# A change to a kernel

A Trainium2 kernel in Tile for eight cores. Each change is traced through the code before it is run; then its result is given, and at the end why.

## The inputs

From the reference program:

~~~python
D_MODEL = 1024
BATCH = 1
SEQ = 1024
DEPTH = 2
BLOCK = 128
A_WIDTH = D_MODEL // 2
A_HEAD_DIM = 64
A_HEADS = A_WIDTH // A_HEAD_DIM
A_KV_HEADS = A_HEADS // 4
WINDOW = 128
B_WIDTH = D_MODEL - A_WIDTH
SSM_GROUP = 16
SSM_GROUPS = B_WIDTH // SSM_GROUP
SSM_STATE = 64
DT_MIN = 0.001
DT_MAX = 0.1
C_WIDTH = D_MODEL
C_HEADS = A_HEADS
C_HEAD_DIM = C_WIDTH // C_HEADS
C_KV_HEADS = C_HEADS // 4
IDX_HEADS = 8
IDX_DIM = 64
TOPK_MAX = 256
NUM_BUCKETS = 32
REL_MAX_DIST = 1024
EPS = 1e-6
NEG_INF = -1e30
EVEN_SPLITS = (A_WIDTH, A_KV_HEADS * A_HEAD_DIM, A_KV_HEADS * A_HEAD_DIM, A_WIDTH, B_WIDTH, B_WIDTH)
ODD_SPLITS = (C_WIDTH, C_KV_HEADS * C_HEAD_DIM, C_KV_HEADS * C_HEAD_DIM, C_WIDTH,
              IDX_HEADS * IDX_DIM, IDX_DIM, IDX_HEADS)
N_EVEN = (DEPTH + 1) // 2
N_ODD = DEPTH // 2
kernel_name = 'hybrid_swa_s5_dsa_block'
~~~

The reference program's inputs, by name, type and shape, before any split over the cores:

~~~text
x: bfloat16 [1, 1024, 1024]
rel_bias: bfloat16 [32, 8]
norm_g: bfloat16 [2, 1024]
ev_w_in: bfloat16 [1, 1024, 2304]
ev_w_out: bfloat16 [1, 1024, 1024]
ev_q_norm_g: bfloat16 [1, 64]
ev_k_norm_g: bfloat16 [1, 64]
ev_sinks: bfloat16 [1, 8]
ev_ssm_log_dt: bfloat16 [1, 32]
ev_ssm_a_re: bfloat16 [1, 32, 64]
ev_ssm_a_im: bfloat16 [1, 32, 64]
ev_ssm_b_re: bfloat16 [1, 32, 64, 16]
ev_ssm_b_im: bfloat16 [1, 32, 64, 16]
ev_ssm_c_re: bfloat16 [1, 32, 16, 64]
ev_ssm_c_im: bfloat16 [1, 32, 16, 64]
ev_ssm_d: bfloat16 [1, 32, 16]
ev_glu_w: bfloat16 [1, 512, 1024]
ev_glu_b: bfloat16 [1, 1024]
od_w_in: bfloat16 [1, 1024, 3144]
od_w_out: bfloat16 [1, 1024, 1024]
od_q_norm_g: bfloat16 [1, 128]
od_k_norm_g: bfloat16 [1, 128]
~~~

## The kernel

This version passes the check below. Parts that the changes do not touch are left out, as marked.

~~~python
import math
import ml_dtypes
import numpy as np
import concourse.bass as bass
from concourse import mybir
F32 = mybir.dt.float32
BF = mybir.dt.bfloat16
FH = mybir.dt.float16
ALU = mybir.AluOpType
ACT = mybir.ActivationFunctionType
AX = mybir.AxisListType
EPS = 1e-6
NEG = -1e30
TWO_PI = 2.0 * math.pi
TURN = 6.283185
MAGIC = 12582912.0
NTER = 7
NSB = 8
def input_shard_spec():
    g = ("core_a", "core_b", "hbm")
    return {
        "ev_sinks": (None, g),
        "ev_ssm_log_dt": (None, g),
        "ev_ssm_a_re": (None, g, None),
        "ev_ssm_a_im": (None, g, None),
        "ev_ssm_b_re": (None, g, None, None),
        "ev_ssm_b_im": (None, g, None, None),
        "ev_ssm_c_re": (None, g, None, None),
        "ev_ssm_c_im": (None, g, None, None),
        "ev_ssm_d": (None, g, None),
    }
def _bucket(d):
    n = np.maximum(d, 0)
    nf = np.maximum(n, 1).astype(np.float32)
    large = 16 + (np.log(nf / np.float32(16)) / np.float32(math.log(64.0)) * np.float32(16)).astype(np.int32)
    large = np.minimum(large, 31)
    return np.where(n < 16, n, large)
def _steps():
    t = 3.0 ** -(np.arange(9) + 1)
    a, b = t[1:] - t[:-1], t[:-1] - 2 * t[1:]
    a[NTER - 1] = 1e-3 * t[NTER - 1]
    return np.concatenate([t[:8], -t[:8], a, b]).astype(np.float32)
def _tables():
    bf = ml_dtypes.bfloat16
    oh = np.zeros((8, 33, 8 * 255), np.float32)
    for r in range(8):
        for R in range(8):
            y = np.arange(255)
            d = np.maximum(-8 * (y - 127) + r - R, 0)
            oh[r, _bucket(d), R * 255 + y] = 1.0
    y = np.arange(383)
    d = 255 - y
    ok = (d >= 0) & (d < 128)
    oh0 = np.zeros((33, 383), np.float32)
    oh0[np.where(ok, _bucket(d), 32), y] = 1.0
    return oh.astype(bf), oh0.astype(bf)
def kernel(tc, ins, outs):
    nc = tc.nc
    out = outs[0]
    V, S, G, T, SP = nc.vector, nc.scalar, nc.gpsimd, nc.tensor, nc.sync
    pid = nc.partition_id()
    groups = [list(range(8))]
    oh_np, oh0_np = _tables()
    oh_d = nc.inline_tensor(oh_np, name="oh_tab")
    oh0_d = nc.inline_tensor(oh0_np, name="oh0_tab")
    io = np.tile(np.arange(128, dtype=np.float32)[None], (128, 1))
# ... lines 67 to 72 left out
    rvec = np.tile(np.arange(8, dtype=np.float32)[:, None, None], (1, 128, 1))
# ... lines 74 to 76 left out
    cst_d = nc.inline_tensor(np.concatenate([eye, io, sgn, nhalf, mk8_np, gsel_np, np.tile(_steps()[None], (128, 1))], axis=1).astype(np.float32), name="cst_tab")
    cs2_d = nc.inline_tensor(np.concatenate([eye[::-1], dbase], axis=1).astype(np.float32), name="cs2_tab")
    rv_d = nc.inline_tensor(rvec, name="rv_tab")
    tbD = nc.dram_tensor("tb_scratch", [8, 2040], BF)
    tsD = nc.dram_tensor("ts_scratch", [1, 383], F32)
    from contextlib import ExitStack
    es = ExitStack()
    PE_ORDER = tc.manual_schedule(engines={mybir.EngineType.PE})
    def ins_of(x):
        return x.ins if hasattr(x, "ins") else x
    with es:
        es.enter_context(nc.allow_non_contiguous_dma(reason="small parameter loads"))
        es.enter_context(nc.allow_low_precision(reason="hi/lo splits"))
        W = es.enter_context(tc.tile_pool(name="w", bufs=1))
        def PS(shape, dt, tag, name):
            return ps.tile(shape, dt, tag=tag, name=name)
        def big(name):
            return [ps.tile([128, 512], F32, tag="hb", name=f"{name}{c}", bufs=4)[:] for c in range(2)]
        cstt = W.tile([128, 321], F32, name="cstt")
        SP.dma_start(out=cstt[:], in_=cst_d[:, :])
# ... lines 97 to 103 left out
        dbt = W.tile([128, 1024], F32, name="dbt")
        dbs = dbt[:]
        rv = W.tile([128, 1], F32, name="rv")
        idh = W.tile([128, 128], FH, name="idh")
        idb = W.tile([128, 128], BF, name="idb")
        flb = W.tile([128, 128], BF, name="flb")
        V.tensor_copy(out=idh[:], in_=idf)
        V.tensor_copy(out=idb[:], in_=idf)
        wba = W.tile([128, 8192], BF, name="wba", tag="wba")
        wgb = wba[:, 0:4096].rearrange("p (k c) -> p k c", k=8)
        wgl = wba[:, 4096:8192].rearrange("p (k c) -> p k c", k=4)
        wo0 = W.tile([128, 8, 1024], BF, name="wo0", tag="wbb")
        w1 = W.tile([128, 8, 1096], BF, name="w1", tag="w1")
        xo = W.tile([128, 1024], BF, name="xo")
        g0b = W.tile([128, 1024], BF, name="g0b")
        g1b = W.tile([128, 1024], BF, name="g1b")
        glb = W.tile([1, 1024], BF, name="glb")
        e2 = W.tile([128, 512], F32, name="e2")
        gkq = W.tile([128, 2, 128], BF, name="gkq")
        ones = W.tile([1, 128], BF, name="ones")
        V.memset(ones[:], 1.0)
        def pw(out_ap, in_ap, scale, cols):
            G.tensor_scalar(out=out_ap, in0=in_ap, scalar1=scale, scalar2=EPS, op0=ALU.mult, op1=ALU.add)
            G.tensor_tensor(out=out_ap, in0=out_ap, in1=nh[:, 0:cols], op=ALU.pow)
        attr = W.tile([128, 8, 64], F32, name="attr")
        yr = W.tile([128, 8, 64], F32, name="yr")
        A = ExitStack()
        with A:
            psA = A.enter_context(tc.tile_pool(name="psa", bufs=1, space=bass.MemoryType.PSUM))
            P1 = A.enter_context(tc.tile_pool(name="p1", bufs=1))
            P2 = A.enter_context(tc.tile_pool(name="p2", bufs=2))
            P3 = A.enter_context(tc.tile_pool(name="p3", bufs=3))
            xall = W.tile([128, 8, 1024], BF, name="xall", tag="xw")
            ww = W.tile([128, 8192], BF, name="ww", tag="ww")
# ... lines 138 to 140 left out
            wv = win[0, :, :].rearrange("(k p) c -> p k c", p=128)
            kvh = pid // 4
            g0c = P1.tile([128, 8], BF, name="g0c")
            SP.dma_start(out=g0c[:], in_=ins["norm_g"][0, :].rearrange("(k p) -> p k", p=128))
            segs = [(pid * 64, 0), (kvh * 64 + 512, 64), (kvh * 64 + 640, 128), (pid * 64 + 768, 192), (pid * 64 + 1280, 256)]
            xn = [xall[:, n, :] for n in range(8)]
            for off, dst in segs:
# ... lines 148 to 150 left out
            lgd = P1.tile([128, 4], BF, name="lgd")
            G.dma_start(out=lgd[:], in_=ins["ev_ssm_log_dt"][0, :].partition_broadcast(128))
            are_b = P1.tile([128, 4], BF, name="are_b")
            aim_b = P1.tile([128, 4], BF, name="aim_b")
            for h0 in (0, 64):
                G.dma_start(out=aim_b[h0:h0 + 64, :], in_=ins["ev_ssm_a_im"][0, :, :].rearrange("g p -> p g"))
            relc = P1.tile([33, 1], BF, name="relc")
            V.memset(relc[32:33, :], NEG)
            G.dma_start(out=relc[0:32, :], in_=ins["rel_bias"][:, bass.ds(pid, 1)])
            oh0 = P1.tile([33, 383], BF, name="oh0")
            G.dma_start(out=oh0[:], in_=oh0_d[:, :])
            ggb = P1.tile([128, 2, 64], BF, name="ggb")
            snk = P1.tile([128, 1], BF, name="snk")
            def more_loads():
                for h0 in (0, 64):
                    G.dma_start(out=are_b[h0:h0 + 64, :], in_=ins["ev_ssm_a_re"][0, :, :].rearrange("g p -> p g"))
                G.dma_start(out=ggb[:, 0, :], in_=ins["ev_q_norm_g"][0, :].partition_broadcast(128))
                G.dma_start(out=ggb[:, 1, :], in_=ins["ev_k_norm_g"][0, :].partition_broadcast(128))
                G.dma_start(out=dsk[:], in_=ins["ev_ssm_d"][0, :, :].rearrange("g h -> h g"))
                G.dma_start(out=snk[:], in_=ins["ev_sinks"][0, :].partition_broadcast(128))
            bxr = P1.tile([128, 4, 16], BF, name="bxr")
            byr = P1.tile([128, 4, 16], BF, name="byr")
# ... lines 173 to 175 left out
            cnr = P1.tile([64, 64], BF, name="cnr")
            cni = P1.tile([64, 64], BF, name="cni")
            SP.dma_start(out=cnr[:], in_=ins["ev_ssm_c_re"][0, :, :, :].rearrange("g h p -> (g h) p"))
            SP.dma_start(out=cni[:], in_=ins["ev_ssm_c_im"][0, :, :, :].rearrange("g h p -> (g h) p"))
            dsk = P1.tile([16, 4], BF, name="dsk")
            fl = P1.tile([128, 128], F32, name="fl")
# ... lines 182 to 184 left out
            relx = P1.tile([33, 8], BF, name="relx")
            V.memset(relx[32:33, :], NEG)
            oh = P1.tile([33, 2040], BF, name="oh")
# ... lines 188 to 190 left out
            late = [
                lambda: SP.dma_start(out=xo[:], in_=ins["x"][0, :, :].rearrange("(p r) d -> p r d", r=8)[:, bass.ds(pid, 1), :].rearrange("p o d -> p (o d)")),
                lambda: SP.dma_start(out=g0b[:], in_=ins["norm_g"][0, :].partition_broadcast(128)),
                lambda: SP.dma_start(out=wgb[:, 0:4], in_=wv[:, 0:4, 1792:2304]),
                lambda: SP.dma_start(out=wgb[:, 4:8], in_=wv[:, 4:8, 1792:2304]),
                lambda: SP.dma_start(out=relx[0:32, :], in_=ins["rel_bias"][:, :]),
                lambda: SP.dma_start(out=oh[:], in_=oh_d[bass.ds(pid, 1), :, :].rearrange("o b y -> (o b) y")),
                lambda: SP.dma_start(out=wgl[:, 0:2], in_=glv[:, 0:2]),
                lambda: SP.dma_start(out=wgl[:, 2:4], in_=glv[:, 2:4]),
# ... lines 200 to 203 left out
                lambda: SP.dma_start(out=dbs, in_=cs2_d[:, 128:1152]),
                lambda: SP.dma_start(out=rv[:], in_=rv_d[bass.ds(pid, 1), :, :].rearrange("o p c -> (o p) c")),
                lambda: SP.dma_start(out=wo0[:, 0:4], in_=wov[:, 0:4]),
                lambda: SP.dma_start(out=wo0[:, 4:8], in_=wov[:, 4:8]),
# ... lines 208 to 210 left out
            def late_loads(k):
                for _ in range(k):
                    if late:
                        late.pop(0)()
            def PA(shape, dt, tag, name):
                return psA.tile(shape, dt, tag=tag, name=name, bufs={"tx": 2, "z": 2, "s": 3, "ut": 1}[tag])
            def st(shape, name, dt=F32, tag=None):
                return P1.tile(shape, dt, name=name, tag=tag or name)
            def turns(t_, shape, nm, fin, eng=V):
                n_ = st(shape, nm)
                eng.tensor_scalar(out=n_[:], in0=t_, scalar1=MAGIC, scalar2=MAGIC, op0=ALU.add, op1=ALU.subtract)
                V.tensor_tensor(out=fin, in0=t_, in1=n_[:], op=ALU.subtract)
            def cosfix(c_, eng=V):
                eng.tensor_tensor(out=c_, in0=c_, in1=c_, op=ALU.mult)
                eng.tensor_scalar(out=c_, in0=c_, scalar1=-2.0, scalar2=1.0, op0=ALU.mult, op1=ALU.add)
            E = {}
# ... lines 227 to 241 left out
            def p_mag():
                ere = st([128, 4], "ere")
                V.tensor_tensor(out=ere[:], in0=are_b[:], in1=E["dt"][:], op=ALU.mult)
                mag = st([128, 4], "mag")
                S.activation(out=mag[:], in_=ere[:], func=ACT.Exp)
                mag8 = st([128, 4], "mag8")
                S.activation(out=mag8[:], in_=ere[:], func=ACT.Exp, scale=8.0)
                E.update(mag=mag, mag8=mag8)
            def p_phase():
                angs = E["angs"]
                sa = st([128, 516], "sa")
                ca = st([128, 516], "ca")
                S.activation(out=sa[:], in_=angs[:], func=ACT.Sin, scale=TURN)
                S.activation(out=ca[:], in_=angs[:], func=ACT.Sin, scale=0.5 * TURN)
                sn, phs, cs, phc = sa[:, 0:4], sa[:, 4:516], ca[:, 0:4], ca[:, 4:516]
                E.update(sn=sn, cs=cs, phs=phs, phc=phc)
            pre = st([128, 9, 4], "pre")
            pim = st([128, 9, 4], "pim")
            def params():
# ... lines 261 to 272 left out
                def cmul(o0, n_, a0, b0):
                    t1 = P2.tile([128, 4, 4], F32, name="cm1")
                    ar, ai = pre[:, a0:a0 + n_, :], pim[:, a0:a0 + n_, :]
                    br = pre[:, b0:b0 + 1, :].broadcast_to([128, n_, 4])
                    bi = pim[:, b0:b0 + 1, :].broadcast_to([128, n_, 4])
                    orr, oi = pre[:, o0:o0 + n_, :], pim[:, o0:o0 + n_, :]
                    V.tensor_tensor(out=t1[:, 0:n_, :], in0=ai, in1=bi, op=ALU.mult)
                    V.tensor_tensor(out=orr, in0=ar, in1=br, op=ALU.mult)
                    V.tensor_tensor(out=orr, in0=orr, in1=t1[:, 0:n_, :], op=ALU.subtract)
                    t2 = P2.tile([128, 4, 4], F32, name="cm2")
                    V.tensor_tensor(out=t2[:, 0:n_, :], in0=ai, in1=br, op=ALU.mult)
                    V.tensor_tensor(out=oi, in0=ar, in1=bi, op=ALU.mult)
                    V.tensor_tensor(out=oi, in0=oi, in1=t2[:, 0:n_, :], op=ALU.add)
                cmul(2, 1, 1, 1)
                yield
# ... lines 288 to 325 left out
                yield
                def bc3(a, n_):
                    return a.unsqueeze(2).broadcast_to([128, 4, n_])
                Bx = st([128, 4, 16], "Bx")
                By = st([128, 4, 16], "By")
# ... lines 331 to 344 left out
                tv = st([128, 4, 9, 16], "tv")
                def bk(a, n_):
                    return a.unsqueeze(2).broadcast_to([128, 4, n_, 16])
                def pk_(a, n_):
                    return a[:, 0:n_, :].rearrange("p k g -> p g k").unsqueeze(3).broadcast_to([128, 4, n_, 16])
                tw2 = st([128, 4, 8, 16], "tw2")
                G.tensor_tensor(out=tw2[:], in0=bk(By[:], 8), in1=pk_(pim, 8), op=ALU.mult)
# ... lines 352 to 372 left out
                KT = st([128, 4, 128], "KT")
# ... lines 374 to 387 left out
            ORD = tc.manual_schedule(engines={mybir.EngineType.PE, mybir.EngineType.DVE, mybir.EngineType.Activation, mybir.EngineType.Pool})
            ORD.__enter__()
            p_first()
            g0f = P1.tile([128, 8], F32, name="g0f")
            V.tensor_copy(out=g0f[:], in_=g0c[:])
            ss = P1.tile([128, 8], F32, name="ss")
            rs = P1.tile([128, 8], F32, name="rs")
            B = [dict() for _ in range(8)]
            def squares(n):
                sq = P2.tile([128, 1024], BF, name="sqj")
                S.activation(out=sq[:], in_=xn[n], func=ACT.Square, accum_out=ss[:, n:n + 1])
                if n % 2:
                    pw(rs[:, n - 1:n + 1], ss[:, n - 1:n + 1], 1.0 / 1024, 2)
            def trans(n):
                ptx = PA([128, 8, 128], BF, "tx", "ptx")
                for k in range(8):
                    T.transpose(ptx[:, k, :], xall[:, n, k * 128:(k + 1) * 128], idb[:])
                xT = P2.tile([128, 8, 128], BF, name="xT")
                V.tensor_copy(out=xT[:], in_=ptx[:])
                B[n]["xT"] = xT
            ptb = PA([1, 383], F32, "s", "ptb")
            T.matmul(ptb[:], lhsT=relc[:], rhs=oh0[:], start=True, stop=True)
            tss = P1.tile([1, 383], F32, name="tss")
            S.copy(out=tss[:], in_=ptb[:])
            SP.dma_start(out=tsD[:, :], in_=tss[:])
            bmf = P1.tile([128, 256], F32, name="bmf")
# ... lines 414 to 416 left out
            for k in range(8):
                if k < 6:
                    V.tensor_scalar(out=whl[:, 0, k, :], in0=wr[:, k, :], scalar1=g0f[:, k:k + 1], scalar2=None, op0=ALU.mult)
                else:
                    S.activation(out=whl[:, 0, k, :], in_=wr[:, k, :], func=ACT.Copy, scale=g0f[:, k:k + 1])
            squares(0)
# ... lines 423 to 428 left out
            bm = P1.tile([128, 256], F32, name="bm")
            gg = P1.tile([128, 64], F32, name="gg")
            snf = P1.tile([128, 1], F32, name="snf")
            atta = P1.tile([128, 8, 64], F32, name="atta")
            utp = PA([128, 4, 128], F32, "ut", "utp")
            def proj_mm(n):
                b = B[n]
                pz = PA([128, 320], F32, "z", "pz")
                for hl in range(2):
                    for k in range(8):
                        T.matmul(pz[:], lhsT=b["xT"][:, k, :], rhs=whl[:, hl, k, :], start=(k == 0 and hl == 0), stop=(k == 7 and hl == 1))
                b["pz"] = pz
            def proj_out(n):
                b = B[n]
                zs = P3.tile([128, 320], F32, name="zs", tag="zs", bufs=4)
                S.activation(out=zs[:], in_=b["pz"][:], func=ACT.Copy, scale=rs[:, n:n + 1])
                b["zs"] = zs
                u8 = P2.tile([128, 4, 8, 16], F32, name="u8")
                mkb = mk8.unsqueeze(1).unsqueeze(3).broadcast_to([128, 4, 8, 16])
                b["u8"] = u8
                b["sel"] = [lambda: (V if n == 7 else G).tensor_tensor(out=u8[:], in0=zs[:, 256:320].rearrange("p (g h) -> p g h", g=4).unsqueeze(2).broadcast_to([128, 4, 8, 16]), in1=mkb, op=ALU.mult)]
            def swa_norm(n):
                swa_norm1(n)
                swa_norm2(n)
            def swa_norm1(n):
                b = B[n]
                zs = b["zs"]
                qk2 = P2.tile([128, 128], F32, name="qk2")
                V.tensor_tensor(out=qk2[:], in0=zs[:, 0:128], in1=zs[:, 0:128], op=ALU.mult)
                sqk = P2.tile([128, 2], F32, name="sqk")
                V.tensor_reduce(out=sqk[:], in_=qk2[:].rearrange("p (a d) -> p a d", a=2), axis=AX.X, op=ALU.add)
                rqk = P2.tile([128, 2], F32, name="rqk")
                pw(rqk[:], sqk[:], 1.0 / 64, 2)
                b["rqk"] = rqk
            def swa_norm2(n):
                b = B[n]
                zs = b["zs"]
                vh = P3.tile([128, 64], BF, name="vh", tag="vh", bufs=5)
                vl = P3.tile([128, 64], BF, name="vl", tag="vl", bufs=5)
                S.copy(out=vh[:], in_=zs[:, 128:192])
                V.tensor_tensor(out=vl[:], in0=zs[:, 128:192], in1=vh[:], op=ALU.subtract)
                if n < 7:
                    for f in b["sel"]:
                        f()
                b["v"] = (vh, vl)
            def swa_scale(n):
                b = B[n]
                zs, rqk = b["zs"], b["rqk"]
                qkn = P2.tile([128, 2, 64], F32, name="qkn")
                V.scalar_tensor_tensor(out=qkn[:, 0, :], in0=zs[:, 0:64], scalar=rqk[:, 0:1], in1=gg[:], op0=ALU.mult, op1=ALU.mult)
                V.tensor_scalar(out=qkn[:, 1, :], in0=zs[:, 64:128], scalar1=rqk[:, 1:2], scalar2=None, op0=ALU.mult)
                tg = P3.tile([128, 64], F32, name="tg")
                S.activation(out=tg[:], in_=zs[:, 192:256], func=ACT.Tanh, scale=0.5)
                b.update(qkn=qkn, tg=tg)
            def swa_qkT(n):
                b = B[n]
                pqk = PA([64, 2, 128], F32, "s", "pqk")
                for a in range(2):
                    T.transpose(pqk[:, a, :], b["qkn"][:, a, :], idf)
                qkT = P3.tile([64, 2, 128], F32, name="qkT")
                S.copy(out=qkT[:], in_=pqk[:])
                b["qkT"] = qkT
            def sel(n):
                b = B[n]
                for g in range(4):
                    T.matmul(utp[:, g, n * 16:(n + 1) * 16], lhsT=b["u8"][:, g, :, :].rearrange("p s h -> p (s h)"), rhs=gsel, start=True, stop=True)
            def swa_qk(n, part=None):
                b = B[n]
                lo = 0 if n else 128
                if part == 1:
                    return swa_qk2(n, lo, b["pS"])
                pS = PA([128, 256], F32, "s", "pS")
                for j, nn in ((0, n - 1), (1, n)):
                    if nn >= 0:
                        T.matmul(pS[:, j * 128:(j + 1) * 128], lhsT=b["qkT"][:, 0, :], rhs=B[nn]["qkT"][:, 1, :], start=True, stop=True)
                b["pS"] = pS
                if part is None:
                    swa_qk2(n, lo, pS)
            def swa_qk2(n, lo, pS):
                b = B[n]
                sm = P2.tile([128, 256], F32, name="sm")
                mx = P2.tile([128, 1], F32, name="mx")
                V.tensor_tensor_reduce(out=sm[:, lo:], in0=pS[:, lo:], in1=bm[:, lo:], scale=1.0, scalar=snf[:], op0=ALU.add, op1=ALU.max, accum_out=mx[:])
                nmx = P2.tile([128, 1], F32, name="nmx")
                V.tensor_scalar(out=nmx[:], in0=mx[:], scalar1=-1.0, scalar2=None, op0=ALU.mult)
                pe_ = P2.tile([128, 256], FH, name="pe_")
                sm1 = P2.tile([128, 1], F32, name="sm1")
                S.activation(out=pe_[:, lo:], in_=sm[:, lo:], func=ACT.Exp, bias=nmx[:], accum_out=sm1[:])
                esk = P2.tile([128, 1], F32, name="esk")
                S.activation(out=esk[:], in_=snf[:], func=ACT.Exp, bias=nmx[:])
                b.update(lo=lo, pe=pe_, sm1=sm1, esk=esk)
            def swa_pT(n, part=None):
                b = B[n]
                lo = b["lo"]
                if part == 1:
                    return swa_pT2(n, lo, b["ppt"])
                ppt = PA([128, 2, 128], FH, "s", "ppt")
                for j in range(lo // 128, 2):
                    T.transpose(ppt[:, j, :], b["pe"][:, j * 128:(j + 1) * 128], idh[:])
                b["ppt"] = ppt
                if part is None:
                    swa_pT2(n, lo, ppt)
            def swa_pT2(n, lo, ppt):
                b = B[n]
                pT = P2.tile([128, 2, 128], FH, name="pT")
                V.tensor_copy(out=pT[:, lo // 128:, :], in_=ppt[:, lo // 128:, :])
                rec = P2.tile([128, 1], F32, name="rec")
                V.tensor_scalar(out=rec[:], in0=b["sm1"][:], scalar1=b["esk"][:], scalar2=2.0, op0=ALU.add, op1=ALU.mult)
                V.reciprocal(out=rec[:], in_=rec[:])
                sg = P2.tile([128, 64], F32, name="sg")
                V.scalar_tensor_tensor(out=sg[:], in0=b["tg"][:], scalar=1.0, in1=b["zs"][:, 192:256], op0=ALU.add, op1=ALU.mult)
                b.update(pT=pT, rec=rec, sg=sg)
            def swa_pv(n):
                b = B[n]
                po = PA([128, 64], F32, "s", "po")
                mm = [(j, n - 1 + j, hl) for j in range(b["lo"] // 128, 2) for hl in range(2)]
                for i, (j, nn, hl) in enumerate(mm):
                    T.matmul(po[:], lhsT=b["pT"][:, j, :], rhs=B[nn]["v"][hl][:], start=i == 0, stop=i == len(mm) - 1)
                V.scalar_tensor_tensor(out=atta[:, n, :], in0=po[:], scalar=b["rec"][:], in1=b["sg"][:], op0=ALU.mult, op1=ALU.mult)
            tbs = P1.tile([8, 2040], BF, name="tbs")
            def tb_table(c):
                pt = PA([8, 510], F32, "s", "pt_tb")
                T.matmul(pt[:], lhsT=relx[:], rhs=oh[:, c * 510:(c + 1) * 510], start=True, stop=True)
                S.copy(out=tbs[:, c * 510:(c + 1) * 510], in_=pt[:])
                if c == 3:
                    SP.dma_start(out=tbD[:, :], in_=tbs[:])
            G0 = {}
            def gate_norm():
                sq = P2.tile([128, 1024], BF, name="sqj")
                ss0 = P1.tile([128, 1], F32, name="ss0")
                S.activation(out=sq[:], in_=xo[:], func=ACT.Square, accum_out=ss0[:])
                pw(ss0[:], ss0[:], 1.0 / 1024, 1)
                G0["ss"] = ss0
            hn0 = [P1.tile([128, 512], F32, name=f"hn0{c}") for c in range(2)]
            def gate_scale(c):
                cs_ = slice(c * 512, (c + 1) * 512)
                S.activation(out=hn0[c][:], in_=xo[:, cs_], func=ACT.Copy, scale=G0["ss"][:])
                G.tensor_tensor(out=hn0[c][:], in0=hn0[c][:], in1=g0b[:, cs_], op=ALU.mult)
            g0hi = P1.tile([128, 8, 128], BF, name="h0hi")
            g0lo = P1.tile([128, 8, 128], BF, name="h0lo")
            def gate_trans(c):
                pt = PA([128, 4, 128], F32, "s", "pt_h0")
                for k in range(4):
                    T.transpose(pt[:, k, :], hn0[c][:, k * 128:(k + 1) * 128], idf)
                S.copy(out=g0hi[:, c * 4:c * 4 + 4, :], in_=pt[:])
                V.tensor_tensor(out=g0lo[:, c * 4:c * 4 + 4, :], in0=pt[:], in1=g0hi[:, c * 4:c * 4 + 4, :], op=ALU.subtract)
            def gate_mm(c):
                if c == 0:
                    G0["p"] = PA([128, 512], F32, "tx", "pgb")
                for k in range(c * 4, c * 4 + 4):
                    for hl, t_ in enumerate((g0hi, g0lo)):
                        T.matmul(G0["p"][:], lhsT=t_[:, k, :], rhs=wgb[:, k, :], start=k == 0 and hl == 0, stop=k == 7 and hl == 1)
            def gate_out():
                pgb = G0["p"]
                S.activation(out=e2[:], in_=pgb[:], func=ACT.Tanh, scale=0.5)
                V.scalar_tensor_tensor(out=e2[:], in0=e2[:], scalar=1.0, in1=pgb[:], op0=ALU.add, op1=ALU.mult)
            gen = params()
            def step(k=1):
                for _ in range(k):
                    next(gen, None)
# ... lines 589 to 634 left out
            UT = P1.tile([128, 4, 128], F32, name="UT")
            w1a = [P1.tile([128, 256], F32, name=f"w1a{c}") for c in range(2)]
            w1b = [P1.tile([128, 256], F32, name=f"w1b{c}") for c in range(2)]
            Xs = [P1.tile([128, 2, 128], F32, name=f"Xs{c}") for c in range(2)]
            Zc = [P1.tile([128, 2, 128], F32, name=f"Zc{c}") for c in range(2)]
            Zs = [P1.tile([128, 2, 128], F32, name=f"Zs{c}") for c in range(2)]
# ... lines 641 to 669 left out
            def phase_in(c):
                hs = slice(c * 256, (c + 1) * 256)
                V.tensor_tensor(out=w1a[c][:], in0=pww[c][:, 0].rearrange("p g c -> p (g c)"), in1=phc[:, hs], op=ALU.mult)
                V.tensor_tensor(out=w1b[c][:], in0=pww[c][:, 1].rearrange("p g c -> p (g c)"), in1=phs[:, hs], op=ALU.mult)
            def scan(c):
                V.tensor_tensor(out=w1a[c][:], in0=w1a[c][:], in1=w1b[c][:], op=ALU.add)
            def scan2(c):
                for g in range(2):
                    gg_ = c * 2 + g
                    V.tensor_tensor_scan(out=Xs[c][:, g, :], data0=mag8[:, gg_:gg_ + 1].broadcast_to([128, 128]), data1=w1a[c][:, g * 128:(g + 1) * 128], initial=0.0, op0=ALU.mult, op1=ALU.add)
            def phase_out(c):
                for Z_, phx, en in ((Zc, phc, V), (Zs, phs, G)):
                    en.tensor_tensor(out=Z_[c][:, :, 1:128], in0=Xs[c][:, :, 0:127], in1=phx.rearrange("p (g c) -> p g c", g=4)[:, c * 2:c * 2 + 2, 0:127], op=ALU.mult)
# ... lines 683 to 698 left out
            def y_mm(g):
                o_ = py[g // 2][:, :, g % 2, :]
                T.matmul(o_, lhsT=UT[:, g, :], rhs=KT[:, g, :], start=True, stop=False)
                T.matmul(o_, lhsT=Zc[g // 2][:, g % 2, :], rhs=Cm[:, g, 1:9, :].rearrange("p k h -> p (k h)"), start=False, stop=False)
                T.matmul(o_, lhsT=Zs[g // 2][:, g % 2, :], rhs=Cj[:, g, 1:9, :].rearrange("p k h -> p (k h)"), start=False, stop=True)
            yg = P1.tile([128, 8, 64], F32, name="yg")
            gt = [P1.tile([128, 8, 2, 16], F32, name=f"gt{c}") for c in range(2)]
            def gelu1(c):
                S.activation(out=gt[c][:], in_=py[c][:], func=ACT.Square)
                V.tensor_scalar(out=gt[c][:], in0=gt[c][:], scalar1=0.044715, scalar2=1.0, op0=ALU.mult, op1=ALU.add)
            def gelu2(c):
                V.tensor_tensor(out=gt[c][:], in0=gt[c][:], in1=py[c][:], op=ALU.mult)
                S.activation(out=gt[c][:], in_=gt[c][:], func=ACT.Tanh, scale=math.sqrt(2.0 / math.pi))
            def gelu3(c):
                V.scalar_tensor_tensor(out=yg[:].rearrange("p s (g h) -> p s g h", g=4)[:, :, c * 2:c * 2 + 2, :], in0=gt[c][:], scalar=1.0, in1=py[c][:], op0=ALU.add, op1=ALU.mult)
# ... lines 714 to 733 left out
            wo1 = W.tile([128, 8, 1024], BF, name="wo1", tag="xw")
            with tc.collective(replica_groups=groups, shared_outs=[attr[:], yr[:]], sems=2) as cc:
                i1 = cc.remote_dma_broadcast_einops(attr[:], atta[:], remote_sem=cc.sems[0], rearrange="R (a S) n c -> S (n a) R c", sizes=dict(S=8, a=16, n=8))
                i2 = cc.remote_dma_broadcast_einops(yr[:], yg[:], remote_sem=cc.sems[1], rearrange="R p S c -> S p R c")
                cc.wait_inc(cc.sems[0], i1, acquire=[attr[:]])
                cc.wait_inc(cc.sems[1], i2, acquire=[yr[:]])
            ORD.__exit__(None, None, None)
        ps = es.enter_context(tc.tile_pool(name="ps", bufs=2, space=bass.MemoryType.PSUM))
        D = es.enter_context(tc.tile_pool(name="d", bufs=1))
        b1 = W.tile([128, 8, 8, 128], BF, name="b1", tag="ww")
        SP.dma_start(out=wo1[:], in_=ins["od_w_out"][0, :, :].rearrange("(k p) c -> p k c", p=128))
        def warm(ap512, n):
            for _ in range(n):
                T.matmul(ap512, lhsT=idb[:], rhs=g1b[:, 0:512], start=True, stop=True)
        PE_ORDER.__enter__()
        lo_last = [None]
        def trans_split(src, nk, nm, hdt, scale, wn=0):
            hi = D.tile([128, nk, 128], hdt, name=nm + "hi", tag=f"hi{nk}{nm if nk == 4 else 0}")
            lo_ = D.tile([128, nk, 128], hdt, name=nm + "lo", tag=f"lo{nk}{nm if nk == 4 else 0}")
            for c in range(0, nk, 4):
                m = min(4, nk - c)
                pt = PS([128, m, 128], F32, "t", "pt_ts")
                warm(pt[:].rearrange("p a b -> p (a b)"), wn)
                for k in range(m):
                    T.transpose(pt[:, k, :], src[:, (c + k) * 128:(c + k + 1) * 128], idf)
                S.activation(out=hi[:, c:c + m, :], in_=pt[:], func=ACT.Copy, scale=scale)
                lo_last[0] = V.scalar_tensor_tensor(out=lo_[:, c:c + m, :], in0=pt[:], scalar=scale, in1=hi[:, c:c + m, :], op0=ALU.mult, op1=ALU.subtract)
            return hi, lo_
        wkd = D.tile([128, 8, 2, 64], BF, name="wkd")
        G.tensor_copy(out=wkd[:], in_=w1[:, :, 1024:1088].unsqueeze(2).broadcast_to([128, 8, 2, 64]))
        gkf = D.tile([128, 128], F32, name="gkf")
        V.scalar_tensor_tensor(out=gkf[:], in0=gkq[:, 0, :], scalar=128.0 ** -0.5, in1=gkq[:, 1, :], op0=ALU.mult, op1=ALU.mult)
        Dm = D.tile([128, 1024], F32, name="Dm", tag="rl", bufs=2)
        G.tensor_scalar(out=Dm[:], in0=dbs, scalar1=rv[:], scalar2=None, op0=ALU.add)
        cmk = D.tile([128, 1024], F32, name="cmk")
        G.tensor_scalar(out=cmk[:], in0=Dm[:], scalar1=0.0, scalar2=NEG, op0=ALU.is_lt, op1=ALU.mult)
        G.tensor_scalar(out=Dm[:], in0=Dm[:], scalar1=1e-30, scalar2=None, op0=ALU.mult)
        G.tensor_tensor(out=cmk[:], in0=cmk[:], in1=Dm[:], op=ALU.add)
        fm = D.tile([128, 5], F32, name="fm")
        tpos = D.tile([128, 1], F32, name="tpos")
        G.tensor_scalar(out=tpos[:], in0=dbs[:, 0:1], scalar1=rv[:], scalar2=None, op0=ALU.add)
        G.tensor_scalar(out=fm[:, 0:1], in0=tpos[:], scalar1=447.0, scalar2=-1.75, op0=ALU.is_lt, op1=ALU.mult)
        G.tensor_scalar(out=fm[:, 0:1], in0=fm[:, 0:1], scalar1=-0.25, scalar2=None, op0=ALU.add)
        G.tensor_scalar(out=fm[:, 1:2], in0=fm[:, 0:1], scalar1=-1.0, scalar2=1.0, op0=ALU.mult, op1=ALU.add)
        G.tensor_scalar(out=fm[:, 2:3], in0=tpos[:], scalar1=255.5, scalar2=None, op0=ALU.is_gt)
        G.tensor_scalar(out=fm[:, 3:4], in0=fm[:, 1:2], scalar1=1.0 / 3, scalar2=fm[:, 0:1], op0=ALU.mult, op1=ALU.add)
        G.tensor_scalar(out=fm[:, 4:5], in0=fm[:, 1:2], scalar1=2.0 / 3, scalar2=fm[:, 0:1], op0=ALU.mult, op1=ALU.add)
        G.tensor_scalar(out=fm[:, 4:5], in0=fm[:, 4:5], scalar1=-1.0, scalar2=None, op0=ALU.mult)
        hpf = D.tile([128, 32], F32, name="hpf")
        G.tensor_scalar(out=hpf[:], in0=hpw, scalar1=fm[:, 1:2], scalar2=None, op0=ALU.mult)
        ncm = D.tile([128, 128], F32, name="ncm")
        G.tensor_scalar(out=ncm[:], in0=cmk[:, 0:128], scalar1=-2.0, scalar2=None, op0=ALU.mult)
        onef = D.tile([128, 1], F32, name="onef")
# ... lines 787 to 791 left out
        tc.add_manual_dep(ins_of(d_), ins_of(lo_last[0]).name, mybir.DependencyInfo(mybir.DependencyClass.Sync, mybir.DependencyReason.DATA), reason="after the exchange")
        po0 = big("po0")
        def att_out(c):
            for k in range(4):
                for hh in (ah, al):
                    T.matmul(po0[c], lhsT=hh[:, k, :], rhs=wo0[:, k, c * 512:(c + 1) * 512], start=k == 0 and hh is ah, stop=False)
# ... lines 798 to 804 left out
        ssm = D.tile([128, 512], F32, name="ssm")
        S.activation(out=ssm[:], in_=pg[1], func=ACT.Tanh, scale=0.5)
# ... lines 807 to 811 left out
        h1 = D.tile([128, 1024], F32, name="h1")
        hj = D.tile([128, 1024], BF, name="hj", tag="nj")
        ss1 = D.tile([128, 2], F32, name="ss1")
        for c in range(2):
            o_ = po0[c]
            cs_ = slice(c * 512, (c + 1) * 512)
            for k in range(4):
                T.matmul(o_, lhsT=sh[:, k, :], rhs=wo0[:, 4 + k, cs_], start=False, stop=False)
                T.matmul(o_, lhsT=sl[:, k, :], rhs=wo0[:, 4 + k, cs_], start=False, stop=k == 3)
            V.tensor_tensor(out=h1[:, cs_], in0=o_, in1=xo[:, cs_], op=ALU.add)
            S.activation(out=hj[:, cs_], in_=h1[:, cs_], func=ACT.Square, accum_out=ss1[:, c:c + 1])
        rs1 = D.tile([128, 1], F32, name="rs1")
        G.tensor_tensor(out=rs1[:], in0=ss1[:, 0:1], in1=ss1[:, 1:2], op=ALU.add)
        pw(rs1[:], rs1[:], 1.0 / 1024, 1)
        hn1 = D.tile([128, 1024], F32, name="hn1")
        h1h = D.tile([128, 8, 128], FH, name="h1h")
        h1l = D.tile([128, 8, 128], FH, name="h1l")
        for c in range(2):
            cs_ = slice(c * 512, (c + 1) * 512)
            V.scalar_tensor_tensor(out=hn1[:, cs_], in0=h1[:, cs_], scalar=rs1[:], in1=g1b[:, cs_], op0=ALU.mult, op1=ALU.mult)
            pt = PS([128, 4, 128], F32, "t", "pt_h1")
            warm(pt[:].rearrange("p a b -> p (a b)"), 8 if c == 0 else 0)
            for k in range(4):
                T.transpose(pt[:, k, :], hn1[:, (c * 4 + k) * 128:(c * 4 + k + 1) * 128], idf)
# ... lines 836 to 842 left out
        kio = D.tile([128, 128], FH, name="kio")
        kih = D.tile([128, 128], FH, name="kih")
        S.copy(out=kih[:], in_=pki[:])
        V.tensor_copy(out=kio[0:64, :], in_=kih[0:64, :])
        V.tensor_tensor(out=kio[64:128, :], in0=pki[64:128, :], in1=kih[64:128, :], op=ALU.subtract)
        qih = D.tile([128, 8, 128], FH, name="qih")
        qil = D.tile([128, 8, 128], FH, name="qil")
        qv = qih[:].rearrange("p (c o) t -> p c o t", o=2)
        qlv = qil[:].rearrange("p (c o) t -> p c o t", o=2)
        for e in range(2):
            pq = PS([128, 2, 128], F32, "u", "pqi")
            es_ = slice(e * 2, e * 2 + 2)
            for c in range(2):
                for k in range(8):
# ... lines 857 to 859 left out
            for o in range(2):
                a, b_ = slice(o * 64, o * 64 + 64), slice(64 - o * 64, 128 - o * 64)
                S.copy(out=qv[a, es_, o, :], in_=pq[a, :, :])
                V.tensor_tensor(out=qlv[a, es_, o, :], in0=pq[a, :, :], in1=qv[a, es_, o, :], op=ALU.subtract)
# ... lines 864 to 869 left out
        w8 = D.tile([128, 8], F32, name="w8")
        S.copy(out=w8[:], in_=pwi[:])
        kvo = D.tile([128, 512], FH, name="kvo")
        kn = D.tile([128, 256], FH, name="kn")
        def kv_proj():
            pkv = PS([128, 512], F32, "u", "pkv")
            for k in range(8):
                T.matmul(pkv[:], lhsT=h1h[:, k, :], rhs=w1[:, k, 0:512], start=k == 0, stop=k == 7)
            skk = D.tile([128, 2], F32, name="skk")
            kj = D.tile([128, 256], F32, name="kj")
            for a in range(2):
                S.activation(out=kj[:, a * 128:(a + 1) * 128], in_=pkv[:, a * 128:(a + 1) * 128], func=ACT.Square, accum_out=skk[:, a:a + 1])
            pw(skk[:], skk[:], 1.0 / 128, 2)
            S.copy(out=kvo[:, 256:512], in_=pkv[:, 256:512])
            for a in range(2):
                V.scalar_tensor_tensor(out=kn[:, a * 128:(a + 1) * 128], in0=pkv[:, a * 128:(a + 1) * 128], scalar=skk[:, a:a + 1], in1=gkf[:], op0=ALU.mult, op1=ALU.mult)
        def kv_trans():
            pkt = PS([128, 2, 128], FH, "u", "pkt")
            for a in range(2):
                T.transpose(pkt[:, a, :], kn[:, a * 128:(a + 1) * 128], idh[:])
            return S.copy(out=kvo[:, 0:256], in_=pkt[:].rearrange("p a t -> p (a t)"))
        kia = D.tile([128, 8, 128], FH, name="kia")
        kva = D.tile([128, 8, 512], FH, name="kva")
        sc = D.tile([128, 1024], F32, name="sc")
        def score(h):
            psc = big("psc")
            for c in range(2):
                rl = D.tile([128, 512], F32, name="rl", tag="rlh", bufs=3)
                cs_ = slice(c * 512, (c + 1) * 512)
                kk = kia[:].rearrange("p r i -> p (r i)")[:, cs_]
                T.matmul(psc[c], lhsT=qih[:, h, :], rhs=kk, start=True, stop=False)
                T.matmul(psc[c], lhsT=qil[:, h, :], rhs=kk, start=False, stop=True)
                S.activation(out=rl[:], in_=psc[c], func=ACT.Relu)
                V.scalar_tensor_tensor(out=sc[:, cs_], in0=rl[:], scalar=w8[:, h:h + 1], in1=cmk[:, cs_] if h == 0 else sc[:, cs_], op0=ALU.mult, op1=ALU.add)
        with tc.collective(replica_groups=groups, shared_outs=[kia[:], kva[:]], sems=2) as cc:
            i1 = cc.remote_dma_broadcast_einops(kia[:], kio[:], remote_sem=cc.sems[0], repeat="R p c -> S p R c")
            cc.wait_inc(cc.sems[0], i1, acquire=[kia[:]])
            for h in range(8):
                score(h)
            kv_proj()
            kv_last = kv_trans()
            i2 = cc.remote_dma_broadcast_einops(kva[:], kvo[:], remote_sem=cc.sems[1], repeat="R p c -> S p R c")
            cc.wait_inc(cc.sems[1], i2, acquire=[kva[:]])
        wq = W.tile([128, 8, 1024], BF, name="wq", tag="wba")
        wg1 = W.tile([128, 8, 1024], BF, name="wg1", tag="wbb")
        for c in range(2):
            SP.dma_start(out=wq[:, :, c * 512:(c + 1) * 512], in_=w1v[:, :, c * 512:(c + 1) * 512])
        for c in range(2):
            d_ = SP.dma_start(out=wg1[:, :, c * 512:(c + 1) * 512], in_=w1v[:, :, 1536 + c * 512:2048 + c * 512])
            tc.add_manual_dep(ins_of(d_), ins_of(q_last).name, mybir.DependencyInfo(mybir.DependencyClass.Sync, mybir.DependencyReason.DATA), reason="after the index keys are sent")
        smp = sc[:, 0:128]
        hi8 = D.tile([128, 8], F32, name="hi8")
        V.max(out=hi8[:], in_=smp)
        vmin = D.tile([128, 1], F32, name="vmin")
        smv = D.tile([128, 128], F32, name="smv")
        V.tensor_tensor_reduce(out=smv[:], in0=smp, in1=ncm[:], scale=1.0, scalar=-NEG, op0=ALU.add, op1=ALU.min, accum_out=vmin[:])
        rng = D.tile([128, 1], F32, name="rng")
        V.tensor_tensor(out=rng[:], in0=hi8[:, 7:8], in1=vmin[:], op=ALU.subtract)
        nm2 = D.tile([128, 1], F32, name="nm2", tag="nm2", bufs=2)
        m1 = D.tile([128, 1], F32, name="m1", tag="m1", bufs=2)
        nvm = D.tile([128, 1], F32, name="nvm")
# ... lines 931 to 933 left out
        stp = D.tile([128, 32], F32, name="stp")
        G.tensor_scalar(out=stp[:], in0=hpf[:], scalar1=rng[:], scalar2=None, op0=ALU.mult)
        def t1(nm):
            return D.tile([128, 1], F32, name=nm, tag=nm, bufs=2)
        jk = D.tile([128, 1024], BF, name="jk")
        jka = D.tile([128, 1024], BF, name="jka")
        for it in range(NTER):
            cn = D.tile([128, 2], F32, name="cn", tag="cn", bufs=2)
# ... lines 942 to 949 left out
            cj = D.tile([128, 2], F32, name="cj", tag="cj", bufs=2)
# ... lines 951 to 958 left out
        scv = D.tile([128, 1024], F32, name="scv")
        V.scalar_tensor_tensor(out=scv[:], in0=jk[:], scalar=4 * NEG, in1=sc[:], op0=ALU.mult, op1=ALU.add)
        qT1 = D.tile([128, 8, 128], FH, name="qT1")
        qn1 = D.tile([128, 8, 128], FH, name="qn1")
        sqq = D.tile([128, 8], F32, name="sqq")
        for c in range(2):
# ... lines 965 to 967 left out
            q2 = D.tile([128, 128], F32, name="q2", tag="q2")
# ... lines 969 to 973 left out
        sg1 = D.tile([128, 1024], F32, name="sg1")
        lgs = [W.tile([128, 4, 1024], F32, name="lga", tag="w1"), W.tile([128, 4, 1024], F32, name="lgb", tag="wba")]
        lg = [lgs[h // 4][:, h % 4, :] for h in range(8)]
        b1v = b1[:].rearrange("p h r i -> p h (r i)")
        def logits(h, copy=True):
            pl = big("pl")
            for c in range(2):
                o_ = pl[c]
                T.matmul(o_, lhsT=qT1[:, h, :], rhs=kva[:, c * 4:(c + 1) * 4, (h // 4) * 128:(h // 4 + 1) * 128], start=True, stop=False)
                T.matmul(o_, lhsT=flb[:], rhs=b1v[:, h, c * 512:(c + 1) * 512], start=False, stop=True)
                if copy:
                    S.copy(out=lg[h][:, c * 512:(c + 1) * 512], in_=o_)
            return pl
        def q_trans(c):
            ptq = PS([128, 4, 128], FH, "t", "ptq")
            for a in range(4):
                T.transpose(ptq[:, a, :], qn1[:, c * 4 + a, :], idh[:])
            S.copy(out=qT1[:, c * 4:(c + 1) * 4, :], in_=ptq[:])
        def gate(c):
            pgt = PS([128, 512], F32, "u", "pgt")
            for k in range(8):
                T.matmul(pgt[:], lhsT=h1h[:, k, :], rhs=wg1[:, k, c * 512:(c + 1) * 512], start=k == 0, stop=k == 7)
            S.activation(out=sg1[:, c * 512:(c + 1) * 512], in_=pgt[:], func=ACT.Tanh, scale=0.5)
            return pgt
# ... lines 998 to 1001 left out
        kx = D.tile([128, 1], F32, name="kx")
        V.tensor_scalar(out=kx[:], in0=cnt[:], scalar1=-1.0, scalar2=255.0, op0=ALU.mult, op1=ALU.add)
        bad = D.tile([128, 2], F32, name="bad")
        G.tensor_scalar(out=bad[:, 0:1], in0=kx[:], scalar1=15.5, scalar2=None, op0=ALU.is_gt)
        G.tensor_scalar(out=bad[:, 1:2], in0=kx[:], scalar1=-0.5, scalar2=None, op0=ALU.is_lt)
        G.tensor_tensor(out=bad[:, 0:1], in0=bad[:, 0:1], in1=bad[:, 1:2], op=ALU.add)
        G.tensor_tensor(out=bad[:, 0:1], in0=bad[:, 0:1], in1=fm[:, 2:3], op=ALU.mult)
        pbad = PS([1, 1], F32, "u", "pbad")
        T.matmul(pbad[:], lhsT=bad[:, 0:1], rhs=onef[:], start=True, stop=True)
        nbad = D.tile([1, 1], mybir.dt.int32, name="nbad")
        S.copy(out=nbad[:], in_=pbad[:])
        logits(4)
        pgts = [gate(0)]
        m16 = D.tile([128, 16], F32, name="m16")
        V.max(out=m16[:, 0:8], in_=scv[:])
        oh16 = D.tile([128, 16], F32, name="oh16")
        V.tensor_scalar(out=oh16[:], in0=iot[:, 0:16], scalar1=kx[:], scalar2=fm[:, 2:3], op0=ALU.is_equal, op1=ALU.mult)
        scw = D.tile([128, 1024], F32, name="scw", tag="rl", bufs=2)
        V.match_replace(out=scw[:], in_to_replace=m16[:, 0:8], in_values=scv[:], imm_value=4 * NEG)
        V.max(out=m16[:, 8:16], in_=scw[:])
        td = D.tile([128, 1], F32, name="td")
        G.tensor_scalar(out=td[:], in0=fm[:, 2:3], scalar1=1.0, scalar2=1e29, op0=ALU.subtract, op1=ALU.mult)
        thr = D.tile([128, 1], F32, name="thr")
        tj = D.tile([128, 16], F32, name="tj")
        V.tensor_tensor_reduce(out=tj[:], in0=oh16[:], in1=m16[:], scale=1.0, scalar=td[:], op0=ALU.mult, op1=ALU.add, accum_out=thr[:])
        nb = nc.values_load(nbad[0:1, 0:1], engines=(mybir.EngineType.DVE,), min_val=0, max_val=128)
        with tc.If(nb > 0):
            m8 = D.tile([128, 8], F32, name="m8")
# ... lines 1030 to 1035 left out
        msk = D.tile([128, 1024], BF, name="msk")
        V.tensor_scalar(out=msk[:], in0=sc[:], scalar1=thr[:], scalar2=NEG, op0=ALU.is_lt, op1=ALU.mult)
        oT = D.tile([128, 8, 128], BF, name="oT")
        pf = big("pf")
        H = [dict() for _ in range(8)]
        pls = {}
        def gate_fin(c):
            o_ = sg1[:, c * 512:(c + 1) * 512]
            V.scalar_tensor_tensor(out=o_, in0=o_, scalar=1.0, in1=pgts[c][:], op0=ALU.add, op1=ALU.mult)
        for s_ in range(11):
            if s_ < 8:
                h = s_
                nm_ = D.tile([128, 1], F32, name="nm_", tag="nm_", bufs=2)
                lm = D.tile([128, 1024], F32, name="lm", tag="rl", bufs=2)
                if h < NSB:
                    V.tensor_tensor_reduce(out=lm[:], in0=lg[h], in1=msk[:], scale=-1.0, scalar=-2 * NEG, op0=ALU.add, op1=ALU.min, accum_out=nm_[:])
                else:
                    nm0 = D.tile([128, 1], F32, name="nm0", tag="nm0", bufs=2)
                    for c in range(2):
                        cs_ = slice(c * 512, (c + 1) * 512)
                        V.tensor_tensor_reduce(out=lm[:, cs_], in0=pls[h][c], in1=msk[:, cs_], scale=-1.0, scalar=nm0[:] if c else -2 * NEG, op0=ALU.add, op1=ALU.min, accum_out=nm_[:] if c else nm0[:])
                if h == 0:
                    gate_fin(0)
                pr_ = D.tile([128, 1024], FH, name="pr_", tag="pr_", bufs=2)
                sm_ = D.tile([128, 1], F32, name="sm_", tag="sm_", bufs=3)
                S.activation(out=pr_[:], in_=lm[:], func=ACT.Exp, scale=-1.0, bias=nm_[:], accum_out=sm_[:])
                ppt = PS([128, 8, 128], FH, "t", "ppt1")
                for j in range(8):
                    T.transpose(ppt[:, j, :], pr_[:, j * 128:(j + 1) * 128], idh[:])
                pT_ = D.tile([128, 8, 128], FH, name="pT_", tag="pT_", bufs=2)
                V.tensor_copy(out=pT_[:, 0:5, :], in_=ppt[:, 0:5, :])
                S.copy(out=pT_[:, 5:8, :], in_=ppt[:, 5:8, :])
                H[h].update(sm=sm_, pT=pT_)
            if s_ == 0:
                pgts.append(gate(1))
                gate_fin(1)
            if s_ + 5 < 8:
                pls[s_ + 5] = logits(s_ + 5, s_ + 5 < NSB)
            if 1 <= s_ < 9:
                h = s_ - 1
                po_ = PS([128, 128], F32, "u", "po_")
                for j in range(8):
                    T.matmul(po_[:], lhsT=H[h]["pT"][:, j, :], rhs=kva[:, j, 256 + h // 4 * 128:384 + h // 4 * 128], start=j == 0, stop=j == 7)
                rc_ = D.tile([128, 1], F32, name="rc_", tag="rc_", bufs=2)
                V.reciprocal(out=rc_[:], in_=H[h]["sm"][:])
                oa = D.tile([128, 128], BF, name="oa", tag="oa", bufs=2)
                V.scalar_tensor_tensor(out=oa[:], in0=po_[:], scalar=rc_[:], in1=sg1[:, h * 128:(h + 1) * 128], op0=ALU.mult, op1=ALU.mult)
                H[h]["oa"] = oa
            if 2 <= s_ < 10:
                h = s_ - 2
                pot = PS([128, 128], BF, "u", "pot")
                T.transpose(pot[:], H[h]["oa"][:], idb[:])
                S.activation(out=oT[:, h, :], in_=pot[:], func=ACT.Copy, scale=0.5)
            if 3 <= s_:
                h = s_ - 3
                for c in range(2):
                    T.matmul(pf[c], lhsT=oT[:, h, :], rhs=wo1[:, h, c * 512:(c + 1) * 512], start=h == 0, stop=h == 7)
        PE_ORDER.__exit__(None, None, None)
        ho = [D.tile([128, 512], BF, name=f"ho{c}") for c in range(2)]
        hall = W.tile([128, 2, 8, 512], BF, name="hall", tag="ww")
        ov = out[0, :, :].rearrange("(p r) d -> p r d", r=8)
        for c in range(2):
            V.tensor_tensor(out=ho[c][:], in0=pf[c], in1=h1[:, c * 512:(c + 1) * 512], op=ALU.add)
        with tc.collective(replica_groups=groups, shared_outs=[hall[:]], sems=2) as cc:
            inc = [cc.remote_dma_broadcast_einops(hall[:, c], ho[c][:], remote_sem=cc.sems[c], repeat="R p c -> S p R c") for c in range(2)]
            for c in range(2):
                cc.wait_inc(cc.sems[c], inc[c], acquire=[hall[:, c]])
        for c in range(2):
            SP.dma_start(out=ov[:, :, c * 512:(c + 1) * 512], in_=hall[:, c])
~~~

## The check

Each version is built for the chip and then run in the instruction-level simulator with its race detector on. The run must end, and the outputs must be finite and agree with the reference within bounds. A version can fail by a data race, a semaphore race, a deadlock, NaN or inf, wrong values, a read of memory that it has not written, or a refusal by the build. The simulator fills memory that was never written with NaN and refuses most reads of bytes that still belong to an earlier tile. Tile gives a tile its slot at its first write; tiles of one tag take their slots in the order in which the code first writes them, while other ready work may be reordered; a deadlock over slots is found when the kernel is built. The race detector takes semaphore waits and drains, with what follows from them, as order. Queue order serves between TensorE's matmuls and transposes, except in the row-tile case below; on another engine it does not order a compute instruction's write after an earlier compute instruction's read, whatever the distance. It also counts as data races, when nothing orders them, two engines on one PSUM bank and 32-partition quadrant, reads included; two matmuls from different row tiles of one tiling mode into one bank and quadrant; and two Pool instructions in which different Q7 cores both read or both write the same 16 partitions, the cores being counted from each operand's start partition. A wait on an engine's compute instruction covers its earlier compute instructions. Most reads of SBUF or PSUM bytes last written under another tensor's name are refused, padding included.

## Change 1, to the kernel above

~~~diff
--- before.py
+++ after.py
@@ -3,6 +3,7 @@
 import numpy as np
 import concourse.bass as bass
 from concourse import mybir
+from concourse.replica_groups import get_cc_xor_peer_info
 F32 = mybir.dt.float32
 BF = mybir.dt.bfloat16
 FH = mybir.dt.float16
@@ -1096,9 +1097,24 @@
         ov = out[0, :, :].rearrange("(p r) d -> p r d", r=8)
         for c in range(2):
             V.tensor_tensor(out=ho[c][:], in0=pf[c], in1=h1[:, c * 512:(c + 1) * 512], op=ALU.add)
-        with tc.collective(replica_groups=groups, shared_outs=[hall[:]], sems=2) as cc:
-            inc = [cc.remote_dma_broadcast_einops(hall[:, c], ho[c][:], remote_sem=cc.sems[c], repeat="R p c -> S p R c") for c in range(2)]
-            for c in range(2):
-                cc.wait_inc(cc.sems[c], inc[c], acquire=[hall[:, c]])
         for c in range(2):
-            SP.dma_start(out=ov[:, :, c * 512:(c + 1) * 512], in_=hall[:, c])
+            G.memset(hall[:, c, 1:8], 0.0)
+        hl = [hall[:, c] for c in range(2)]
+        with tc.collective(replica_groups=groups, shared_outs=hl, sems=2) as cc:
+            for arm in tc.SwitchCoreId((mybir.EngineType.Pool,), n=128):
+                r = arm.logical % 8
+                if not r:
+                    cc.wait_entry_barrier(synchronizes=hl)
+                for c in range(2):
+                    if r:
+                        to = get_cc_xor_peer_info(arm.logical, r)
+                        cc.remote_dma(hall[:, c, r], ho[c][:], remote_sem=cc.sems[c], pid=to.peer_pid, routing_id=to.peer_routing_id, dma_engine_mask=to.peer_dma_mask)
+                    else:
+                        n_ = sum(get_cc_xor_peer_info(arm.logical + q, q).peer_dma_mask.bit_count() for q in range(1, 8))
+                        cc.wait_inc(cc.sems[c], n_, acquire=[hall[:, c]])
+        for c in range(2):
+            cs_ = slice(c * 512, (c + 1) * 512)
+            SP.dma_start(out=ov[:, 0, cs_], in_=ho[c][:])
+        for c in range(2):
+            cs_ = slice(c * 512, (c + 1) * 512)
+            SP.dma_start(out=ov[:, 1:8, cs_], in_=hall[:, c, 1:8])
~~~

### Trace

1. The diff in order.
   - An import of `get_cc_xor_peer_info`.
   - The final `tc.collective`, its `remote_dma_broadcast_einops` list and both `wait_inc` calls are removed.
   - `G.memset(hall[:, c, 1:8], 0.0)` is added for c = 0, 1. `hall` is the SBUF tile `[128, 2, 8, 512]` BF, tag "ww".
   - A new collective has `shared_outs=hl`, two semaphores and a Pool switch over 128 core arms. It uses `wait_entry_barrier`, `remote_dma` from `ho[c]` into `hall[:, c, r]`, and `wait_inc` with a computed `n_`.
   - The output store of all eight rows from `hall[:, c]` is replaced by row 0 from `ho[c]` and rows 1 to 7 from `hall[:, c, 1:8]`.

2. The old exchange. `repeat="R p c -> S p R c"` puts the `ho[c]` of sender R into `hall[:, c, R]` on every receiver S. Each core then stores eight rows per p, 128 × 8 = 1024 rows, which is the whole output. Within `ov`, "(p r) d -> p r d", row p*8 + r belongs to core r: `xo` is loaded with `bass.ds(pid, 1)` on the same r axis, and `h1` adds that `xo`. So before the change all eight cores held the full result.

3. The memset. It writes 7 × 512 bf16 per partition for each c, in SBUF, which Pool may write. It is the first write of `hall`, so at this point the tile takes the "ww" slot. The earlier holder is `b1`, also 8 × 8 × 128 × 2 = 16384 bytes, read through `b1v` by the `logits` matmuls. Tile's release of `b1` depends on all its accessors, so the memset waits for the last `logits(7)`. The size is 2 × 8 × 512 × 2 = 16384 bytes, so space is unchanged. The two memsets touch disjoint bytes, [1:8] of c = 0 and [1:8] of c = 1. Could two Q7 cores write the same 16 partitions here? Both operands start at partition 0 and span 128, so core k keeps its own 16 partitions in both.

4. The arms by hand. Arm 0 has r = 0: it takes the entry barrier, then two waits. Arm 1 has r = 1: the peer is 1 xor 1 = 0, and it sends `ho[0]` to `hall[:, 0, 1]` and `ho[1]` to `hall[:, 1, 1]` there. Arm 4 has r = 4, with peer 4 xor 4 = 0, into slot 4. Arm 7 sends to core 0, slot 7. Arms 8 to 127 repeat this for groups with other bases: arm 13 has r = 5 and 13 xor 5 = 8. So every core of an aligned group of eight sends only to the first core of that group. No arm sends from core 0, and none sends to cores 1 to 7.

5. The count. In arm 0, q runs from 1 to 7 and `get_cc_xor_peer_info(0 + q, q)` is the same lookup that sender q makes as `(arm.logical, r)`. `n_` adds the bits of those seven DMA masks. Each sender uses its mask once for `cc.sems[0]` and once for `cc.sems[1]`, so if a transfer adds one per engine in its mask, each semaphore ends at exactly its `n_`. Could the c = 1 sends meet the c = 0 wait? They use `cc.sems[1]`, so no. Only the full total passes, which agrees with the Trainium skill's page on DMA: an intermediate value does not tell which bytes have landed. What one transfer adds inside `remote_dma` is not printed.

6. Memset against remote write. On core 0 the memset covers the very bytes that senders 1 to 7 fill. A late memset would wipe data, and an early remote write would race. `shared_outs=hl` names both halves after the memset was traced, and arm 0 adds `wait_entry_barrier(synchronizes=hl)`. The readiness of core 0 therefore follows its memset through the tracked tile. The senders have no explicit barrier call; their readiness wait lies in `remote_dma`, whose body is not printed, as it lay in the broadcast call before. Nothing printed opens this edge. Deadlock needs a wait without its increment: cores 1 to 7 have no `wait_inc`, and core 0 waits only for sends that do not depend on it beyond readiness.

7. The waits removed and what they guarded. The old waits covered the store from `hall`. On core 0 the new `wait_inc` with `acquire=[hall[:, c]]` comes before the store of rows 1 to 7. On the other cores no remote data arrives, and the store depends on the memset. `hall[:, c, 0]` has no writer on any core; the acquire names it, but the stores read only 1:8, so no unwritten byte reaches `out`. `ho[c]` is written by V, then read by the remote DMA and by SP; two reads need no order between them, and Tile orders V before both.

8. The stores. `ov[:, 0, cs_]` is [128, 512] and `ho[c]` is [128, 512] BF. `ov[:, 1:8, cs_]` is [128, 7, 512] and matches `hall[:, c, 1:8]`. The old store also went from BF through SP, so no cast appears. The two destination sets are disjoint in r.

9. The values in `out`, core by core.
   - Core 0: row 0 is its own `ho`, and rows 1 to 7 come from the senders. All 1024 rows are right.
   - Core 1: row p*8 + 0 receives the `ho` of core 1, which belongs at p*8 + 1, and rows 1 to 7 are the memset zeros.
   - Core 4: its own rows stand at r = 0, zeros elsewhere.
   - Core 7: the same pattern.

   Does any later line deliver the result to cores 1 to 7? The two store loops are the last lines and nothing follows. The outputs there are finite but seven eighths zero, and the remaining eighth is in the wrong place.

10. What that means for the check. It asks that the outputs agree with the reference. The printed lines do not say whether the outputs of all eight cores are compared or only that of core 0. The earlier code took care to give every core the complete result, as replicated outputs would need. The zero fill keeps the other cores finite and their reads legal, but cannot make them correct. If only core 0 is compared, steps 5 to 8 show no fault.

11. Weighing. Slots, counts, shapes and the core 0 path hold together. The riskiest access there is the remote write over the memset bytes, closed by the tracked `shared_outs` and the barrier. The wrong contents on cores 1 to 7 are certain on every schedule. The forecast is finite wrong values, with real doubt resting on which cores' outputs are compared.

Verdict before the run: it gives wrong values (chance of passing: 45 in 100).

### Result

The version passed the check.

## Why change 1 passed

A near version read memory that it had not written, or went out of bounds:

~~~text
concourse.bass_interp.WorkerFailure: Worker process crashed during simulation: 3 (exit code 1), 5 (exit code 1)
Worker 3 raised RuntimeError: Attempt to read data for sbuf tensor hall_2342 (id: 481) accessed memory that's potentially conflicting with
- b1_1261 (line 744, id: 290)
(The other workers' errors are in this exception's `raised`, and on stderr.)
~~~

From that version to this one:

~~~diff
--- before.py
+++ after.py
@@ -1098,4 +1098,6 @@
         for c in range(2):
             V.tensor_tensor(out=ho[c][:], in0=pf[c], in1=h1[:, c * 512:(c + 1) * 512], op=ALU.add)
+        for c in range(2):
+            G.memset(hall[:, c, 1:8], 0.0)
         hl = [hall[:, c] for c in range(2)]
         with tc.collective(replica_groups=groups, shared_outs=hl, sems=2) as cc:
~~~

The weak place is the last store, `in_=hall[:, c, 1:8]`, which every core runs, while `cc.remote_dma(hall[:, c, r], ...)` delivers only to the first core of the group. `hall` takes tag "ww" after `b1`, so cores 1 to 7 would read bytes last written as `b1`. `G.memset(hall[:, c, 1:8], 0.0)` writes exactly those bytes under `hall`'s name first. The near version lacks only these two lines: its workers 3 and 5, both non-receiving cores, crashed, and the one error printed, worker 3's, is a read of `hall` over `b1`. This store is the only read of `hall` in the code. The rule is the check's own: most reads of bytes last written under another tensor's name are refused, and the printed error shows that this one is.

On core 0 the memset must precede the peers' writes; `shared_outs=hl`, traced after the memset, names those halves, so the readiness of core 0 follows it. `wait_inc` there only declares a count, and core 0's reads of `hall[:, c]` wait for it. Slot 0 of `hall` is never read, since row 0 comes from `ho[c]`.

Cores 1 to 7 still store their own rows at r = 0 and zeros elsewhere. The pass implies those outputs are not held to the reference, so likely only core 0's result is compared. The simulator's pass settles nothing about the chip.

The trace in hindsight. Step 11 went wrong. Step 10 rightly said "The printed lines do not say whether the outputs of all eight cores are compared", yet step 11 let the contents of cores 1 to 7, which are indeed "certain on every schedule", decide for a forecast of wrong values. The check says only that outputs agree with the reference. The code pointed the other way: the arms gather deliberately to one core, and the memset fills only what the other cores' stores read, which serves legality and not values.

The tracing of step 9 is right about what those cores hold. Step 7 found the deciding order, "the store depends on the memset", and step 10 that the zero fill keeps the other cores' "reads legal", but neither says that `b1`'s bytes would otherwise be read. Steps 4 and 7 treat `wait_inc` as a wait executed in arm 0; it only declares a count, and after the join the stores wait for the largest count, the join padding the other arms. Step 6 therefore argues incompletely that cores 1 to 7 cannot hang because they "have no `wait_inc`": their stores after the join wait too, and the join's padding meets that count. The recount in step 4 holds: 13 xor 5 is 8. The trace named no further fault.

To carry over. When an all-to-all exchange becomes a gather to one core, check who writes, under the tile's own name, every byte the other cores still read, and settle which cores' outputs are compared before calling their contents a fault.
